# A change to a kernel

A Trainium2 kernel in raw Bass. Each change is traced through the code before it is run; then its result is given, and at the end why.

## The inputs

From the reference program:

~~~python
D_MODEL = 1024
BATCH = 1
SEQ = 512
DEPTH = 1
CHUNK = 64
SB_BLOCK = 128
SB_HEADS = 8
SB_HEAD_DIM = 64
SB_WIDTH = SB_HEADS * SB_HEAD_DIM
RET_HEADS = 8
RET_QK_DIM = 64
RET_V_DIM = 128
RET_QK_WIDTH = RET_HEADS * RET_QK_DIM
RET_V_WIDTH = RET_HEADS * RET_V_DIM
IN_COLS = 3 * SB_WIDTH + 2 * RET_QK_WIDTH + 2 * RET_V_WIDTH
N_BRANCHES = 2
ROPE_BASE = 10000.0
N_GROUPS = 4
EXPERTS_PER_GROUP = 4
N_EXPERTS = N_GROUPS * EXPERTS_PER_GROUP
TOP_K_IN_GROUP = 2
D_FF_EXPERT = 512
EPS = 1e-6
HEAD_DIM = 64
MIX_WIDTH = D_MODEL
N_HEADS_A = (MIX_WIDTH // 2) // HEAD_DIM
N_HEADS_B = (MIX_WIDTH // 2) // HEAD_DIM
D_NOPE = HEAD_DIM
D_ROPE = HEAD_DIM // 2
KV_RANK = 2 * HEAD_DIM
V_DIM = HEAD_DIM
IDX_HEADS = 8
IDX_DIM = HEAD_DIM
TOPK_MAX = 256
Q_BLOCK = 128
DILATED_PATTERNS = ((128, 1), (512, 4), (2048, 16))
CROSS_HEADS = 4
CROSS_HEAD_DIM = D_MODEL // CROSS_HEADS
MEM_TOKENS = 256
D_FF = 4 * D_MODEL
ROPE_THETA = 10000.0
NORM_EPS = 1e-6
_drawn_inputs = setup_inputs
def setup_inputs(seed=0):
    out = dict(first_inputs(seed))
    for name, value in second_inputs(seed + 1).items():
        if name != "x":
            out[name + "_2"] = value
    return out
def setup_inputs(seed=0):
    import zlib
    import numpy as np
    out = dict(_drawn_inputs(seed))
    spreads = {}
    factors = {'b_gate': 3.686,
     'ret_norm_g': 3.066,
     'b_group_router': 3.861,
     'b_expert_router': 4.508,
     'norm_mix_g_2': 3.004,
     'kv_norm_g_2': 8.0,
     'norm_cross_g_2': 8.0,
     'norm_mem_g_2': 8.0,
     'norm_mlp_g_2': 9.664,
     'norm_final_g_2': 7.425}
    for name, (base, spread) in spreads.items():
        noise = np.random.default_rng([zlib.crc32(name.encode()), seed]).standard_normal(out[name].shape)
        drawn = base * np.exp(spread * noise) if base else spread * noise
        out[name] = __import__('jax').numpy.asarray(drawn.astype(out[name].dtype))
    for name, factor in factors.items():
        out[name] = (out[name] * factor).astype(out[name].dtype)
    return out
~~~

## The kernel

This version passes the check below. Parts that the changes do not touch are left out, as marked.

~~~python
import numpy as np
import concourse.bass as bass
from concourse import mybir
F32 = mybir.dt.float32
FR = mybir.dt.float32r
I32 = mybir.dt.int32
U32 = mybir.dt.uint32
ACT = mybir.ActivationFunctionType
ALU = mybir.AluOpType
AX = mybir.AxisListType
P = 128
D = 1024
S = 512
KT = D // P
TB = S // P
HEADS = 8
HD = 64
RV = 128
NG, NE = 4, 16
# ... lines 20 to 30 left out
MOE_RING = 12
MOE_AHEAD = 4
PAIRS = NE // 2
SEG = {512: 0, 384: 512, 128: 896, 256: 1024}
SPAN = 1280
COLS = {}
# ... lines 37 to 59 left out
def build(nc, d, stop=None):
# ... lines 61 to 63 left out
    def sem(name):
        global COUNT
        COUNT+=1
        return nc.alloc_semaphore(name)
# ... lines 68 to 79 left out
    before = at("before", 130, [P, P])
# ... lines 81 to 95 left out
    def load_chunk(sp, c, i=0):
# ... lines 97 to 101 left out
    def split_hi(act, c, tiles_before, i=0, ti=0):
# ... lines 103 to 107 left out
        act.activation(w_hi[c % RING][:, :], raw[c % RING][:, :], ACT.Copy).then_inc(hi_ready, 1)
# ... lines 109 to 125 left out
    def dense_sync(sp, name, after=None):
# ... lines 127 to 134 left out
    def dense_pool(pool, name, after=None, between=None):
# ... lines 136 to 212 left out
    n_squared, n_added, n_summed, n_rooted, n_inverted, n_scaled, n_high, n_low = (
        sem("norm_" + x) for x in ("squared", "added", "summed", "rooted", "inverted", "scaled", "high", "low"))
    norms = {"sums": 0, "all": 0, "split": 0}
    class Norm:
# ... lines 217 to 264 left out
        def act_split(self, act):
            if self.hi is not None:
                for kt in range(KT):
                    act.wait_ge(n_scaled, KT * self.a + kt + 1)
                    act.activation(self.hi[:, kt, :], self.y[kt % 3][:, :], ACT.Copy).then_inc(n_high, 1)
# ... lines 270 to 275 left out
        def add_square(self, dve, kt):
# ... lines 277 to 282 left out
            dve.tensor_tensor(self.sum[:, :], a[:, :], b[:, :], ALU.add).then_inc(n_added, 1)
        def vector_invert(self, dve):
            dve.wait_ge(n_rooted, self.u + 1)
            dve.reciprocal(self.rstd[:, :], self.rms[:, :]).then_inc(n_inverted, 1)
        def vector_split(self, dve, ready=None):
# ... lines 288 to 311 left out
    def link(dve, ins):
        steps["dve"] += 1
        ins.then_inc(dve_step, 1)
        dve.wait_ge(dve_step, steps["dve"])
    def add_residual(dve, name, norm=None):
        t0 = FIRST_TILE[name]
        dve.wait_ge(bank_free, t0 + 4)
        for t in range(KT):
            dve.wait_ge(tile_done, t0 + t + 1)
            dve.tensor_tensor(res[:, t, :], res[:, t, :], psum[:, (t0 + t) % 4, :], ALU.add).then_inc(bank_free, 1)
# ... lines 322 to 345 left out
    with nc.Block() as block:
# ... lines 347 to 372 left out
        def _(act):
# ... lines 374 to 378 left out
            dense_act(act, "sb_q", lambda e, i, j, bank: e.activation(
                sb_q[:, j, :], psum[:, bank, :], ACT.Copy, scale=HD ** -0.5).then_inc(bank_free, 1))
            dense_act(act, "sb_k", lambda e, i, j, bank: e.activation(
                sb_k[:, j, :], psum[:, bank, :], ACT.Copy).then_inc(bank_free, 1))
# ... lines 383 to 394 left out
    Z = [flat[:, 1536 * b:1536 * b + SPAN] for b in range(2)]
    z_done, log1p_steps, l_done, lm_done, c_done, w_done, wm_done, y_done, y_high, y_low = (
        sem("sb_" + n) for n in ("scores", "log1p_steps", "softplus", "masked", "logs", "weights",
# ... lines 398 to 401 left out
    with nc.Block() as block:
        @block.tensor
        def _(pe):
            pe.wait_ge(bank_free, FIRST_TILE["gate_sb"] + 4)
            def scores(h):
# ... lines 407 to 414 left out
            def logs(h):
                pe.wait_ge(lm_done, h + 1)
                for j in range(TB):
                    o, n = span(j)
                    mm = pe.matmul(Z[h % 2][:, o:o + n], neg_tri[:, :], za[h % 2][:, o:o + n],
                                   start=False, stop=True, skip_group_check=True)
                    for j2 in range(j + 1, TB):
                        o2, n2 = span(j2)
                        mm = pe.matmul(Z[h % 2][:, o + n - n2:o + n], neg_ones[:, :], za[h % 2][:, o2:o2 + n2],
# ... lines 424 to 435 left out
            scores(0)
            for h in range(HEADS):
                if h + 1 < HEADS:
                    scores(h + 1)
# ... lines 440 to 444 left out
        def _(dve):
            def softplus(h):
                dve.wait_ge(log1p_steps, 3 * h + 3)
                dve.scalar_tensor_tensor(out=za[h % 2][:, :], in0=Z[h % 2], scalar=0.0, in1=za[h % 2][:, :],
                                         op0=ALU.max, op1=ALU.add).then_inc(l_done, 1)
# ... lines 450 to 459 left out
        def _(act):
            def log1p(h):
# ... lines 462 to 464 left out
                act.activation(za[h % 2][:, :], Z[h % 2], ACT.Abs).then_inc(log1p_steps, 1)
                act.wait_ge(log1p_steps, 3 * h + 1)
                act.activation(za[h % 2][:, :], za[h % 2][:, :], ACT.Exp, scale=-1.0).then_inc(log1p_steps, 1)
                act.wait_ge(log1p_steps, 3 * h + 2)
                act.activation(za[h % 2][:, :], za[h % 2][:, :], ACT.Ln, bias=1.0).then_inc(log1p_steps, 1)
            def weights(h):
# ... lines 471 to 473 left out
                act.activation(zw[h % 2][:, :], Z[h % 2], ACT.Exp).then_inc(w_done, 1)
            def high(p):
                act.wait_ge(y_done, 2 * p + 2)
                act.activation(y_hi[:, p, :], psum[:, 6 + p % 2, :], ACT.Copy).then_inc(y_high, 1)
# ... lines 478 to 487 left out
        def _(pool):
            def mask(buf, done):
                for j in range(TB):
                    o, _ = span(j)
                    ins = pool.affine_select(out=buf[:, o:o + P], in_=buf[:, o:o + P], compare_op=ALU.is_gt, fill=0.0,
                                             base=0, pattern=[[1, P]], channel_multiplier=-1)
                ins.then_inc(done, 1)
# ... lines 495 to 508 left out
    class Rotary:
# ... lines 510 to 542 left out
        def pool(self, pool, name, q, narrow_out=None):
            t = self.t[(self.first[name] + q) % 2]
            pool.wait_ge(bank_free, FIRST_TILE[name] + 2 * q + 2 + 4)
            if narrow_out is not None:
                pool.tensor_tensor(narrow_out, t[0][:, :], t[1][:, :], ALU.add).then_inc(rotated, 2)
            else:
                pool.tensor_tensor(t[0][:, :], t[0][:, :], t[1][:, :], ALU.subtract).then_inc(rotated, 1)
                pool.tensor_tensor(t[2][:, :], t[2][:, :], t[3][:, :], ALU.add).then_inc(rotated, 1)
        def move(self, sp, name, out, q, heads=4):
# ... lines 552 to 567 left out
    def gate_scalar(act):
        dense_act(act, "gate_sb", lambda e, i, j, bank: e.activation(
            gate[:, bass.ds(4 * i + j, 1), :], psum[:, bank:bank + 1, :], ACT.Sigmoid,
            bias=cols[:, bass.ds(4 * i + j + COLS["bgate"], 1)]).then_inc(bank_free, 1))
        for name in ("sb_out", "ret_q", "ret_k"):
            dense_act(act, name)
        dense_act(act, "ret_v", lambda e, i, j, bank: e.activation(
            ret_v[:, j % 4, bass.ds(512 * i + 256 * (j // 4), 256)], psum[:, bank, 0:256], ACT.Copy)
# ... lines 576 to 590 left out
    prod = [at(f"ret_prod{b}", 176 + 5 * b, [P, SPAN]) for b in range(2)]
# ... lines 592 to 595 left out
    rs_done, rp_done, rv_done, rc_done, rsq_done, rm_done, rr_done, ri_done, ry_done = (
        sem("ret_" + n) for n in ("scores", "decayed", "values", "copied", "squared", "summed", "rooted", "inverted",
                                  "normed"))
# ... lines 599 to 605 left out
    def retention_tensor(pe):
        rot1.wait(pe, "ret_k", 1)
        pe.wait_ge(bank_free, FIRST_TILE["ret_g"] + 4)
        def scores(h):
# ... lines 610 to 612 left out
            for j in range(TB):
                o, n = span(j)
                mm = pe.matmul(Z[h % 2][:, o:o + n], ret_k[r:r + HD, h // 2, j * P:(j + 1) * P],
# ... lines 616 to 630 left out
        scores(0)
        for h in range(HEADS):
            if h + 1 < HEADS:
                scores(h + 1)
# ... lines 635 to 638 left out
    def retention_vector(dve):
        def decayed(h):
# ... lines 641 to 644 left out
            for j in range(TB):
                o, n = span(j)
                ins = dve.tensor_tensor(prod[h % 2][:, o:o + n], Z[h % 2][:, o:o + n], dec[h % 2][:, 0:n], ALU.mult)
            ins.then_inc(rp_done, 1)
        def norm(h):
            dve.wait_ge(rr_done, h + 1)
            dve.reciprocal(rq[2][h % 2][:, :], rq[1][h % 2][:, :]).then_inc(ri_done, 1)
# ... lines 652 to 660 left out
    def retention_scalar(act):
        for h in range(HEADS + 1):
            if h < HEADS:
                act.wait_ge(rv_done, h + 1)
                act.activation(ret_y[:, h, :], psum[:, 6 + h % 2, :], ACT.Copy).then_inc(rc_done, 1)
# ... lines 666 to 668 left out
            if h >= 1:
# ... lines 670 to 673 left out
                act.activation(rq[1][g % 2][:, :], psum[:, 6 + g % 2, :], ACT.Sqrt, scale=1.0 / RV, bias=col("eps"))\
# ... lines 675 to 684 left out
    norm_mem = Norm("norm_mem", mem, "mem", 184, n_tok=MEM, hi=m_high, lo=m_low, bank=7, rstd_kb=140, y_kb=141)
# ... lines 686 to 696 left out
    def mix_scalar(act):
        t0, c0 = FIRST_TILE["ret_g"], FIRST_CHUNK["ret_g"]
        norm_mem.act_sum(act, lambda e, kt: e.wait_ge(mem_landed, 16), root=False)
        def high(t):
            act.wait_ge(g_mul, t + 1)
            act.activation(y_hi[:, t, :], g_tmp[t % 4][:, :], ACT.Copy).then_inc(g_hi, 1)
# ... lines 703 to 713 left out
        dense_act(act, "gate_ret", lambda e, i, j, bank: e.activation(
            gate2[:, bass.ds(4 * i + j, 1), :], psum[:, bank:bank + 1, :], ACT.Sigmoid,
            bias=cols[:, bass.ds(4 * i + j + COLS["bgate"] + KT, 1)]).then_inc(bank_free, 1))
        norm_mem.act_root(act)
        t0, c0 = FIRST_TILE["ret_out"], FIRST_CHUNK["ret_out"]
        for t in range(KT):
            act.wait_ge(m_add, t + 1)
            act.activation(x_hi[:, t, :], mix[:, t, :], ACT.Copy).then_inc(m_hi, 1)
# ... lines 722 to 724 left out
    def mix_vector(dve):
# ... lines 726 to 744 left out
        for t in range(KT):
# ... lines 746 to 751 left out
            dve.tensor_tensor(mix[:, t, :], mix[:, t, :], m_tmp[t % 4][:, :], ALU.add).then_inc(m_add, 1)
# ... lines 753 to 813 left out
    b_router, ranks, dest = small("bias", [P, NR]), small("ranks", [P, 36]), small("dest", [P, 2, TB], I32)
# ... lines 815 to 827 left out
    empty = small("empty", [P, LISTS], I32)
    r_in, lg_done, tr_done, tr_read, hn_stored, gdif_done, gexp_done, edif_done, eexp_done, both_done, rank_done, \
        slot_done, slots_zero, slots_full, list_landed = (sem("route_" + n) for n in (
            "in", "logits", "transposed", "rows_read", "rows_stored", "gdif", "gexp", "edif", "eexp", "both", "ranks",
            "slots", "zero", "full", "landed"))
# ... lines 833 to 839 stand in the diff
        pool.tensor_copy(token_col[b][:, :], list_tokens[:, bass.ds(2 * n + b, 1)]).then_inc(col_done, 1)
        pool.wait_ge(col_done, 4 * n + b + 1)
        pool.sem_inc(wait_seen, 1)
        pool.indirect_dma_start(
# ... lines 844 to 853 left out
    with nc.Block() as block:
        @block.sync
        def _(sp):
            for t, n in ((w_router, "w_router"), (b_router, "b_router"), (ranks, "ranks"), (dest, "dest"), (empty, "empty")):
                sp.dma_start(t[tuple([slice(None)] * len(t.shape))], d[n]).then_inc(r_in, 16)
            sp.wait_ge(r_in, 80)
# ... lines 860 to 866 stand in the diff
            sp.wait_ge(bank_free, FIRST_TILE["v_mem"] + KT + 4)
            sp.dma_start(kc_rows, kc_out[:, :, :]).then_inc(kv_moved, 16)
            sp.dma_start(vc_rows, vc_out[:, :, :]).then_inc(kv_moved, 16)
        @block.tensor
# ... lines 871 to 904 left out
        def _(act):
            def rows(q):
                for half in range(2):
# ... lines 908 to 910 left out
                    act.activation(hn_tok[q % 2][:, half * 512:(half + 1) * 512], psum[:, 4 + half, :], ACT.Copy)\
# ... lines 912 to 916 left out
            dense_act(act, "k_mem", lambda e, i, j, bank: e.activation(
                kc_out[:, 4 * i + j, :], psum[:, bank, 0:MEM], ACT.Copy).then_inc(bank_free, 1), between=lambda: rows(0))
# ... lines 919 to 925 left out
            dense_act(act, "v_mem", lambda e, i, j, bank: e.activation(
                vc_out[:, j % 2, bass.ds(512 * i + 256 * (j // 2), 256)], psum[:, bank, 0:256], ACT.Copy)
# ... lines 928 to 930 left out
        def _(dve):
            def first_best(values, top, eq, order, otop, one, nth, n):
                link(dve, dve.tensor_reduce(top, values, AX.X, ALU.max))
                link(dve, dve.tensor_tensor(eq[:, :, :], values, wide(top, [P, TB, n], 2), ALU.is_equal))
                link(dve, dve.tensor_tensor(order[:, :, :], eq[:, :, :], wide(nth, [P, TB, n], 1), ALU.mult))
                link(dve, dve.tensor_reduce(otop[:, :], order[:, :, :], AX.X, ALU.max))
# ... lines 937 to 941 left out
            link(dve, dve.tensor_tensor(lg[:, :, :], psum[:, 6, 0:TB * NR].rearrange("p (q n) -> p q n", n=NR), wide(b_router[:, :], [P, TB, NR], 1), ALU.add))
# ... lines 943 to 945 left out
            link(dve, dve.tensor_scalar(gpen[:, :, :], goh[:, :, :], BIG, -BIG, ALU.mult, ALU.add))
# ... lines 947 to 950 left out
            for q in range(TB):
                ins = dve.tensor_tensor(ml4[:, q], ml4[:, q], wide(gpen[:, q, :], [P, NG, 4], 2), ALU.add)
            link(dve, ins)
            first_best(ml[:, :, :], best[:, 0, :], eeq, eord, etop, eoh[:, 0], ranks[:, NG:NG + NE], NE)
            link(dve, dve.scalar_tensor_tensor(out=ml[:, :, :], in0=eoh[:, 0], scalar=-2 * BIG, in1=ml[:, :, :],
                                               op0=ALU.mult, op1=ALU.add))
            first_best(ml[:, :, :], best[:, 1, :], eeq, eord, etop, eoh[:, 1], ranks[:, NG:NG + NE], NE)
            dve.tensor_tensor(edif[:, :], best[:, 1, :], best[:, 0, :], ALU.subtract).then_inc(edif_done, 1)
            dve.tensor_tensor(both[:, :, :], eoh[:, 0], eoh[:, 1], ALU.add).then_inc(both_done, 1)
            for k in range(2):
                ins = dve.tensor_tensor(pick[:, k], eoh[:, k], wide(ranks[:, NG + NE:NG + 2 * NE], [P, TB, NE], 1), ALU.mult)
            link(dve, ins)
            for k in range(2):
                ins = dve.tensor_reduce(eid[:, k, :], pick[:, k], AX.X, ALU.add)
            link(dve, ins)
            dve.wait_ge(rank_done, 1)
            for k in range(2):
                ins = dve.tensor_tensor(pick[:, k], psum[:, 6, 0:TB * NE].rearrange("p (q e) -> p q e", e=NE),
                                        eoh[:, k], ALU.mult)
            link(dve, ins)
            for k in range(2):
                ins = dve.tensor_reduce(rank[:, k, :], pick[:, k], AX.X, ALU.add)
            link(dve, ins)
            link(dve, dve.tensor_scalar(w1[:, :, :], rank[:, :, :], float(P), None, ALU.is_ge))
            for n in (2, 3):
                src, dst = (w1, window) if n == 2 else (window, w1)
                link(dve, dve.scalar_tensor_tensor(out=dst[:, :, :], in0=rank[:, :, :], scalar=float(n * P),
                                                   in1=src[:, :, :], op0=ALU.is_ge, op1=ALU.add))
            link(dve, dve.tensor_scalar(slot_f[:, :, :], rank[:, :, :], float(LISTS), None, ALU.mult))
            link(dve, dve.scalar_tensor_tensor(out=slot_f[:, :, :], in0=w1[:, :, :], scalar=float(NE - P * LISTS),
                                               in1=slot_f[:, :, :], op0=ALU.mult, op1=ALU.add))
            link(dve, dve.tensor_tensor(slot_f[:, :, :], slot_f[:, :, :], eid[:, :, :], ALU.add))
            dve.tensor_copy(slot_i[:, :, :], slot_f[:, :, :]).then_inc(slot_done, 1)
            link(dve, dve.tensor_reduce(cmax[:, :], psum[:, 7, 0:NE], AX.X, ALU.max))
            link(dve, dve.tensor_scalar(rounds[:, :], cmax[:, :], float(P + 1), 1.0, ALU.is_ge, ALU.add))
            for n in (2, 3):
                link(dve, dve.scalar_tensor_tensor(out=rounds[:, :], in0=cmax[:, :], scalar=float(n * P + 1),
                                                   in1=rounds[:, :], op0=ALU.is_ge, op1=ALU.add))
            link(dve, dve.tensor_copy(rounds_i[:, :], rounds[:, :]))
            dve.wait_ge(gexp_done, 1)
            link(dve, dve.tensor_reduce(gsum[:, :], gexp[:, :, :], AX.X, ALU.add))
            link(dve, dve.reciprocal(pg[:, :], gsum[:, :]))
            dve.wait_ge(eexp_done, 1)
            link(dve, dve.tensor_scalar(eden[:, :], eexp[:, :], 1.0, None, ALU.add))
            link(dve, dve.reciprocal(einv[:, :], eden[:, :]))
# ... lines 996 to 1030 left out
    def expert_loop(eng, body):
        n_rounds = rounds_of(eng)
        with eng.Fori(0, n_rounds) as r:
            with eng.Fori(0, PAIRS) as i:
                body(r * PAIRS + i, i, r)
        return n_rounds
    with nc.Block() as block:
        @block.sync
        def _(sp):
            sp.wait_ge(kv_moved, 32)
            sp.wait_ge(credits, 1)
            def body(n, i, r):
# ... lines 1043 to 1056 stand in the diff
            def body(n, i, r):
                for b in range(2):
                    pool.wait_ge(tr[1], 2 * n + b + 1)
                    pool.sem_inc(wait_seen, 1)
                    pool.tensor_copy(row_col[b][:, :], list_rows[:, bass.ds(2 * n + b, 1)]).then_inc(col_done, 1)
# ... lines 1062 to 1072 left out
            n_rounds = expert_loop(pool, body)
            for b in range(2):
                pool.wait_ge(xg_landed[b], n_rounds * (16 * PAIRS) + 16)
                pool.sem_inc(wait_seen, 1)
        @block.tensor
        def _(pe):
            pe.sem_inc(moe_used, MOE_RING)
# ... lines 1080 to 1088 left out
                    for k in range(4):
                        mm = pe.transpose(psum[:, 6 + half, k * P:(k + 1) * P],
                                          xg[b][:, (4 * half + k) * P:(4 * half + k + 1) * P], ident[:, :])
                    mm.then_inc(tr[half], 1)
# ... lines 1093 to 1100 stand in the diff
                        mm.then_inc(moe_used, 1)
                mm.then_inc(moe_used, 1)
            def hidden_t(n, b):
                pe.wait_ge(h_ready, 2 * n + b + 1)
                pe.wait_ge(ht_read, 2 * n + b + 1)
                for k in range(4):
                    mm = pe.transpose(psum[:, 6, k * P:(k + 1) * P], hid[b][:, k * P:(k + 1) * P], ident[:, :])
                mm.then_inc(ht_done, 1)
# ... lines 1109 to 1116 stand in the diff
                                   ring[8 + 2 * b + k // 2][:, (k % 2) * D + half * 512:(k % 2) * D + half * 512 + 512],
                                   start=(k == 0), stop=(k == 3))
                if half == 0:
                    mm.then_inc(yy_done, 1)
# ... lines 1121 to 1144 left out
        def _(act):
            def rows_t(n, b):
                act.wait_ge(tr[0], 2 * n + b + 1)
                act.activation(xt[b][:, 0:4, :].rearrange("p k n -> p (k n)"), psum[:, 6, :], ACT.Copy)\
                   .then_inc(tr_ev[0], 1)
            def body(n, i, r):
                for b in range(2):
                    act.wait_ge(moe_used, MOE_RING * (n + 1) + 4 * b + 4)
                    act.activation(hid[b][:, :], psum[:, 2 * b, :], ACT.Silu).then_inc(silu_done, 1)
                for b in range(2):
                    for half in range(2):
# ... lines 1156 to 1160 left out
                        else:
                            act.wait_ge(moe_used, MOE_RING * (n + 1) + 2 * b + 10)
                        act.activation(yo[b][:, half * 512:half * 512 + 512], psum[:, 4 + half, :], ACT.Copy)\
# ... lines 1164 to 1195 left out
    norm3 = Norm("norm3", res, g12, 154, hi=x_hi, lo=x_lo, y_kb=164, sums=False)
    norm3.rstd = r12
    with nc.Block() as block:
# ... lines 1199 to 1205 left out
        def _(dve):
            def add(n):
# ... lines 1208 to 1210 left out
                dve.tensor_tensor(r4, r4, psum[:, 1 + n % 4, :].rearrange("p (k n) -> p k n", n=P), ALU.add)\
# ... lines 1212 to 1214 left out
            for q in range(TB):
# ... lines 1216 to 1218 left out
                dve.scalar_tensor_tensor(out=ysum[:, q, :], in0=yrow[1][q][:, :], scalar=gates2[:, 1, q:q + 1],
                                         in1=ysum[:, q, :], op0=ALU.mult, op1=ALU.add).then_inc(ys2, 1)
                if q >= 1:
                    add(2 * q - 2)
                    add(2 * q - 1)
            add(6)
            add(7)
            dve.wait_ge(eroot, 1)
            link(dve, dve.reciprocal(r1[:, :], erms[:, :]))
# ... lines 1228 to 1231 left out
            link(dve, dve.reciprocal(r2[:, :], erms[:, :]))
# ... lines 1233 to 1243 left out
        def _(act):
# ... lines 1245 to 1254 left out
            act.activation(erms[:, :], psum[:, 5, :], ACT.Sqrt, scale=1.0 / D, bias=col("eps")).then_inc(eroot, 1)
            act.wait_ge(esum_done, 1)
            act.activation(erms[:, :], esum[:, :], ACT.Sqrt, scale=1.0 / D, bias=col("eps")).then_inc(eroot, 1)
# ... lines 1258 to 1286 left out
    bias = at("kept_bias", 178, [P, SPAN])
# ... lines 1288 to 1303 left out
    INDEX = [(qt, h, SEG[P * (qt + 1)], P * (qt + 1)) for qt in range(1, TB) for h in range(HEADS)]
    names = ("q_idx", "k_idx", "ckv_wi", "q_nope", "q_rope", "k_rope", "q_b", "k_b", "v_b")
    def project_sync(sp):
        sp.dma_start(w_uk[:, :, :], d["w_uk"]).then_inc(proj_in, 16)
        o = SEG[P]
        sp.dma_start(bias[:, o:o + P], d["causal"][:, o:o + P]).then_inc(proj_in, 16)
# ... lines 1310 to 1312 left out
    def project_gpsimd(pool):
# ... lines 1314 to 1316 left out
        for qt in range(1, TB):
            o = SEG[P * (qt + 1)] + P * qt
            pool.wait_ge(li_added, HEADS * qt)
            pool.affine_select(out=bias[:, o:o + P], in_=bias[:, o:o + P], compare_op=ALU.is_ge, fill=-BIG,
# ... lines 1321 to 1327 left out
    def project_scalar(act):
# ... lines 1329 to 1333 left out
        act.activation(c_kv[:, :], psum[:, t0 % 4, :], ACT.Copy)
        act.activation(kv_sq[:, :], psum[:, t0 % 4, :], ACT.Square).then_inc(bank_free, 1)
        act.wait_ge(tile_done, t0 + 2)
        act.activation(w_eff[:, :, :].rearrange("p q h -> p (q h)"), psum[:, (t0 + 1) % 4, 0:TB * HEADS], ACT.Copy,
                       scale=HEADS ** -0.5 * HD ** -0.5).then_inc(bank_free, 1)
        split_hi(act, FIRST_CHUNK["ckv_wi"] + 2, t0 + 2)
        act.wait_ge(kv_summed, 1)
        act.activation(kv_rms[:, :], psum[:, 4, :], ACT.Sqrt, scale=1.0 / P, bias=col("eps")).then_inc(kv_rooted, 1)
# ... lines 1342 to 1347 left out
        dense_act(act, "q_nope", lambda e, i, j, bank: e.activation(
            qn[:, j, :], psum[:, bank, :], ACT.Copy).then_inc(bank_free, 1))
        act.wait_ge(ct_done, 1)
        act.activation(c_tok[:, :, :].rearrange("p q c -> p (q c)"), psum[:, 7, :], ACT.Copy).then_inc(ct_read, 1)
        for h in range(HEADS):
            act.wait_ge(ql_done, h + 1)
            act.activation(q_lat[:, h, :], psum[:, 4 + h % 4, :], ACT.Copy).then_inc(ql_read, 1)
        for name in ("q_rope", "k_rope", "q_b", "k_b"):
            dense_act(act, name)
        dense_act(act, "v_b", lambda e, i, j, bank: e.activation(
            v_b[:, j % 4, 256 * (j // 4):256 * (j // 4) + 256], psum[:, bank, 0:256], ACT.Copy).then_inc(bank_free, 1))
    def project_vector(dve):
        norm3.vector_split(dve, ready=lambda: None)
        rot2.vector(dve, "q_idx", 2)
        for kt in range(KT):
# ... lines 1363 to 1366 left out
        dve.reciprocal(kv_rstd[:, :], kv_rms[:, :]).then_inc(kv_inverted, 1)
# ... lines 1368 to 1371 left out
        for u, (qt, h, o, n) in enumerate(INDEX):
            dve.wait_ge(li_relu, u + 1)
            if h == 0:
                dve.tensor_scalar(bias[:, o:o + n], relu[u % 2][:, 0:n], w_eff[:, qt, h:h + 1], None, ALU.mult)\
                   .then_inc(li_added, 1)
            else:
                dve.wait_ge(li_added, u)
                dve.scalar_tensor_tensor(out=bias[:, o:o + n], in0=relu[u % 2][:, 0:n],
                                         scalar=w_eff[:, qt, h:h + 1], in1=bias[:, o:o + n],
                                         op0=ALU.mult, op1=ALU.add).then_inc(li_added, 1)
        def keep_eight(qt):
            o, n = SEG[P * (qt + 1)], P * (qt + 1)
            link(dve, dve.max(top8[:, :], bias[:, o:o + n]))
            link(dve, dve.match_replace(bias[:, o:o + n], top8[:, :], bias[:, o:o + n], -3e38))
        rounds8 = [qt for qt in range(1, TB) for _ in range(TOPK // 8)]
# ... lines 1387 to 1390 left out
        for k, turn in enumerate(turns8):
            upto = len(rounds8) * (5, 8, 10, 12)[k] // 12
            for qt in rounds8[done:upto]:
                keep_eight(qt)
            done = upto
            turn()
        for qt in rounds8[done:]:
            keep_eight(qt)
        link(dve, dve.tensor_scalar(bias[:, 0:SEG[P]], bias[:, 0:SEG[P]], -2e38, -BIG, ALU.is_gt, ALU.mult))
        o = SEG[2 * P]
        link(dve, dve.tensor_scalar(bias[:, o:o + 2 * P], bias[:, o:o + 2 * P], -2e38, -BIG, ALU.is_gt, ALU.mult))
    def project_tensor(pe):
# ... lines 1403 to 1409 left out
        for kt in range(KT):
# ... lines 1411 to 1429 left out
        for u, (qt, h, o, n) in enumerate(INDEX):
# ... lines 1431 to 1433 left out
            mm = pe.matmul(psum[:, 4 + u % 4, 0:n], q_i[r:r + HD, h // 2, qt * P:(qt + 1) * P],
# ... lines 1435 to 1455 left out
    A_HEADS = 2 * HEADS
    score = [at(f"score{b}", 48 + 5 * b, [P, SPAN]) for b in range(2)]
    prob_t = [at(f"prob_t{b}", 58 + 5 * b, [P, SPAN]) for b in range(2)]
    dil_bias = at("dil_bias", 68, [P, SPAN])
    o_lat = [at(f"o_lat{b}", 73 + 2 * b, [P, S]) for b in range(2)]
# ... lines 1461 to 1468 stand in the diff
        sp.dma_start(w_uv[:, :, :], d["w_uv"]).then_inc(a_in, 16)
        sp.dma_start(dil_bias[:, :], d["dil_bias"]).then_inc(a_in, 16)
    def attend_tensor(pe):
        def scores(h):
            if h >= 2:
                pe.wait_ge(t_read, h - 1)
            for qt in reversed(range(TB)):
                n = P * (qt + 1)
                o = SEG[n]
                out, q = Z[h % 2][:, o:o + n], slice(qt * P, (qt + 1) * P)
# ... lines 1479 to 1481 left out
                else:
                    r, g = HD * (h % 2), h % HEADS // 2
                    parts = [(q_b[r:r + HD, g, q], k_b[r:r + HD, g, 0:n])]
                for k, (lhs, rhs) in enumerate(parts):
# ... lines 1486 to 1492 stand in the diff
                    src = SEG[P * (qt + 1)] + P * j
                    dst = o + P * (qt - j)
                    mm = pe.transpose(Z[h % 2][:, dst:dst + P], score[h % 2][:, src:src + P], ident[:, :])
            mm.then_inc(t_done, 1)
        def values(h):
            r = HD * (h % 2)
            pe.wait_ge(t_read, h + 1)
            if h < HEADS:
                if h >= 1:
                    pe.wait_ge(ol_read, h)
                out = psum[:, 6, :]
            else:
                out = psum[r:r + HD, 7, :]
                if h % 2 == 0:
                    pe.wait_ge(av_low, h // 2)
# ... lines 1508 to 1512 left out
            mm.then_inc(ol_done if h < HEADS else av_done, 1)
        def from_latents(h):
            r = HD * (h % 2)
            pe.wait_ge(ol_read, h + 1)
            if h == 0:
                pe.wait_ge(a_in, 32)
            if h % 2 == 0 and h >= 2:
                pe.wait_ge(av_low, h // 2)
            pe.matmul(psum[r:r + HD, 7, :], w_uv[:, h, :], o_lat[h % 2][:, :], start=True, stop=True)\
              .then_inc(av_done, 1)
# ... lines 1523 to 1525 left out
        scores(0)
        for h in range(A_HEADS + 1):
            if h + 1 < A_HEADS:
                scores(h + 1)
            if h < A_HEADS:
# ... lines 1531 to 1535 left out
    def attend_vector(dve):
        def low(p):
            dve.wait_ge(av_high, p + 1)
            dve.tensor_tensor(y_lo[:, p, :], psum[:, 7, :], y_hi[:, p, :].bitcast(F32), ALU.subtract)\
               .then_inc(av_low, 1)
        def softmax(h):
            b = h % 2
            scale = (HD + 32) ** -0.5 if h < HEADS else HD ** -0.5
            dve.wait_ge(s_done, h + 1)
            if h >= 2:
                dve.wait_ge(t_done, h - 1)
            if h == 0:
# ... lines 1548 to 1573 stand in the diff
                low(h // 2 - 1)
        low(A_HEADS // 2 - 1)
    def attend_scalar(act):
        def high(p):
            act.wait_ge(av_done, 2 * p + 2)
            act.activation(y_hi[:, p, :], psum[:, 7, :], ACT.Copy).then_inc(av_high, 1)
# ... lines 1580 to 1591 stand in the diff
                act.wait_ge(ol_done, min(h - 1, HEADS))
            if h - 2 >= HEADS:
                act.wait_ge(av_done, h - 1)
            act.activation(prob_t[h % 2][:, :], Z[h % 2], ACT.Copy).then_inc(t_read, 1)
        def copy_latents(h):
            act.wait_ge(ol_done, h + 1)
            if h >= 2:
                act.wait_ge(av_done, h - 1)
# ... lines 1600 to 1605 stand in the diff
            if 1 <= h <= HEADS:
                copy_latents(h - 1)
            if h + 1 < A_HEADS:
                exp(h + 1)
# ... lines 1610 to 1615 stand in the diff
            project_sync(sp)
            attend_sync(sp)
# ... lines 1618 to 1623 stand in the diff
            attend_scalar(act)
        @block.vector
        def _(dve):
            project_vector(dve)
# ... lines 1628 to 1634 left out
    norm_cross = Norm("norm_cross", res, "cross", 160, hi=x_hi, lo=x_lo, bank=4)
    norm_mlp = Norm("norm_mlp", res, "mlp", 160, hi=x_hi, lo=x_lo, bank=4)
# ... lines 1637 to 1643 left out
    cs_done, cs_max, cs_exp, cs_norm, ct_done2, ct_read2, cv_done, cv_high, cv_low = (
        sem("cross_" + n) for n in ("scores", "max", "exp", "normed", "probs_t", "probs_t_read", "values",
                                    "values_high", "values_low"))
    with nc.Block() as block:
# ... lines 1648 to 1659 left out
        def _(act):
            residual_act(act, "out2", norm_cross)
            norm_cross.act_split(act)
            dense_act(act, "q_cross", lambda e, i, j, bank: e.activation(
                qc[:, bass.ds(4 * i + j, 1), :], psum[:, bank:bank + 1, :], ACT.Copy).then_inc(bank_free, 1))
            def exp(h):
                act.wait_ge(cs_max, h + 1)
                for q in range(TB):
                    ins = act.activation(cs[h % 2][:, q, :], flat[:, 1024 * (h % 2) + 256 * q:1024 * (h % 2) + 256 * (q + 1)],
                                         ACT.Exp, bias=cnm[h % 2][:, q:q + 1], scale=CH_DIM ** -0.5,
                                         accum_out=csm[h % 2][:, q:q + 1])
                ins.then_inc(cs_exp, 1)
            def copy_t(h):
# ... lines 1673 to 1675 left out
                act.activation(ct[h % 2][:, :, :].rearrange("p m n -> p (m n)"), flat[:, 2048:3072], ACT.Copy)\
                   .then_inc(ct_read2, 1)
            def high(t):
                act.wait_ge(cv_done, t + 1)
                act.activation(y_hi[:, t, :], psum[:, 6 + t % 2, :], ACT.Copy).then_inc(cv_high, 1)
            exp(0)
            for h in range(CH_HEADS):
                if h + 1 < CH_HEADS:
                    exp(h + 1)
# ... lines 1685 to 1689 left out
        def _(dve):
            add_residual(dve, "out2", norm_cross)
            norm_cross.vector_split(dve)
            def top(h):
                b = h % 2
                dve.wait_ge(cs_done, h + 1)
                link(dve, dve.tensor_reduce(cmx[b][:, :], flat[:, 1024 * b:1024 * b + 1024]
                                            .rearrange("p (q n) -> p q n", n=MEM), AX.X, ALU.max))
                dve.tensor_scalar(cnm[b][:, :], cmx[b][:, :], -CH_DIM ** -0.5, None, ALU.mult).then_inc(cs_max, 1)
            def normalise(h):
                b = h % 2
                dve.wait_ge(cs_exp, h + 1)
                link(dve, dve.reciprocal(cin[b][:, :], csm[b][:, :]))
                dve.tensor_tensor(cs[b][:, :, :], cs[b][:, :, :], wide(cin[b][:, :], [P, TB, MEM], 2), ALU.mult)\
                   .then_inc(cs_norm, 1)
# ... lines 1705 to 1709 left out
            for h in range(CH_HEADS):
                if h + 1 < CH_HEADS:
                    top(h + 1)
                normalise(h)
# ... lines 1714 to 1720 left out
        def _(pe):
# ... lines 1722 to 1726 left out
            def scores(h):
# ... lines 1728 to 1754 left out
            scores(0)
            for h in range(CH_HEADS):
                if h + 1 < CH_HEADS:
                    scores(h + 1)
# ... lines 1759 to 1863 left out
def _layout(v):
# ... lines 1865 to 1898 left out
    gu = np.concatenate([ge, ue], axis=1).reshape(PAIRS, 8, P, CHUNK_COLS)
    w_moe = np.concatenate([gu, de.reshape(PAIRS, 4, P, CHUNK_COLS)], axis=1)
# ... lines 1901 to 1916 left out
    decay = np.exp(log_gamma[:, None, None] * dist) * seen * HD ** -0.5
# ... lines 1918 to 1920 left out
    dil_bias = np.zeros((P, SPAN))
    causal = np.zeros((P, SPAN))
    for q in range(TB):
        n = P * (q + 1)
        dil_bias[:, SEG[n]:SEG[n] + n] = dil[q * P:(q + 1) * P, :n]
        causal[:, SEG[n]:SEG[n] + n] = np.where(rel[q * P:(q + 1) * P, :n] >= 0, 0, -BIG)
    wuk, wuv = a["w_uk_2"][0], a["w_uv_2"][0]
    small = np.concatenate([a["w_group_router"][0], a["w_expert_router"][0]], axis=1)
    return {
        "x": np.ascontiguousarray(a["x"][0].T.reshape(KT, P, S).transpose(1, 0, 2)),
        "mem": np.ascontiguousarray(a["mem_2"][0].T.reshape(KT, P, MEM).transpose(1, 0, 2)),
        "w_dense": w_dense, "w_moe": np.ascontiguousarray(w_moe[:, MOE_AHEAD:]),
        "w_moe_ahead": np.roll(w_moe[:, :MOE_AHEAD], -1, axis=0), "cols": np.ascontiguousarray(params),
# ... lines 1934 to 1942 left out
        "decay": decay.astype(f32), "dil_bias": dil_bias.astype(f32), "causal": causal.astype(f32),
# ... lines 1944 to 1961 left out
~~~

## The check

Each version is built for the chip and then run in the instruction-level simulator with its race detector on. The run must end, and the outputs must be finite and agree with the reference within bounds. A version can fail by a data race, a semaphore race, a deadlock, NaN or inf, wrong values, a read of memory that it has not written, or a refusal by the build. The simulator fills memory that was never written with NaN and refuses most reads of bytes that still belong to an earlier tile. The race detector takes semaphore waits and drains, with what follows from them, as order. Queue order serves between TensorE's matmuls and transposes, except in the row-tile case below; on another engine it does not order a compute instruction's write after an earlier compute instruction's read, whatever the distance. It also counts as data races, when nothing orders them, two engines on one PSUM bank and 32-partition quadrant, reads included; two matmuls from different row tiles of one tiling mode into one bank and quadrant; and two Pool instructions in which different Q7 cores both read or both write the same 16 partitions, the cores being counted from each operand's start partition. A wait on an engine's compute instruction covers its earlier compute instructions. Most reads of SBUF or PSUM bytes last written under another tensor's name are refused, padding included.

## Change 1, to the kernel above

~~~diff
--- before.py
+++ after.py
@@ -833,7 +833,7 @@
     hn_half = [sem(f"route_rows_stored{b}") for b in range(2)]
     ring = [at(f"moe_w{s}", (48 + 8 * s) if s < 8 else (144 + 8 * (s - 8)), [P, CHUNK_COLS]) for s in range(MOE_RING)]
     xg = [at(f"moe_x{b}", 176 + 4 * b, [P, D]) for b in range(2)]
-    moe_landed = [sem(f"moe_landed{s}") for s in range(MOE_RING)]
+    moe_landed = [sem(f"moe_landed{s}") for s in range(MOE_RING // 2)]
     xg_landed = [sem(f"moe_x_landed{b}") for b in range(2)]
     col_done, wait_seen, tokens_ready = sem("moe_column"), sem("moe_wait_seen"), sem("route_tokens")
     def gather(pool, n, b):
@@ -860,7 +860,7 @@
             sp.dma_start(slots.rearrange("(p l) o -> p (l o)", p=P), empty[:, :]).then_inc(slots_zero, 16)
             dense_sync(sp, "k_mem")
             for s in range(MOE_AHEAD):
-                sp.dma_start(ring[s][:, :], d["w_moe_ahead"][PAIRS - 1, s]).then_inc(moe_landed[s], 16)
+                sp.dma_start(ring[s][:, :], d["w_moe_ahead"][PAIRS - 1, s]).then_inc(moe_landed[s // 2], 16)
             sp.wait_ge(slots_full, 16 * 2 * TB)
             sp.dma_start(list_rows[:, :], slots.rearrange("(p l) o -> p (l o)", p=P)).then_inc(list_landed, 16)
             dense_sync(sp, "v_mem")
@@ -1043,14 +1043,14 @@
                 for s in range(MOE_AHEAD, MOE_RING):
                     sp.wait_ge(moe_used, MOE_RING * n + s + 1)
                     sp.dma_start(ring[s][:, :], d["w_moe"][bass.ds(i, 1), s - MOE_AHEAD].rearrange("a p n -> p (a n)"))\
-                      .then_inc(moe_landed[s], 16)
+                      .then_inc(moe_landed[s // 2], 16)
                 for s in range(MOE_AHEAD):
                     sp.wait_ge(moe_used, MOE_RING * n + MOE_RING + s + 1)
                     sp.dma_start(ring[s][:, :], d["w_moe_ahead"][bass.ds(i, 1), s].rearrange("a p n -> p (a n)"))\
-                      .then_inc(moe_landed[s], 16)
+                      .then_inc(moe_landed[s // 2], 16)
             n_rounds = expert_loop(sp, body)
-            for s in range(MOE_AHEAD):
-                sp.wait_ge(moe_landed[s], n_rounds * (16 * PAIRS) + 16)
+            for s in range(MOE_AHEAD // 2):
+                sp.wait_ge(moe_landed[s], n_rounds * (32 * PAIRS) + 32)
                 sp.sem_inc(wait_seen, 1)
         @block.gpsimd
         def _(pool):
@@ -1093,8 +1093,8 @@
             def project(n, b, m):
                 for kt in range(KT):
                     s = 4 * b + 2 * m + kt // 4
-                    if kt % 4 == 0:
-                        pe.wait_ge(moe_landed[s], 16 * n + 16)
+                    if kt == 0:
+                        pe.wait_ge(moe_landed[s // 2], 32 * n + 32)
                     mm = pe.matmul(psum[:, 2 * b + m, :], xt[b][:, kt, :],
                                    ring[s][:, (kt % 4) * FF:(kt % 4 + 1) * FF], start=(kt == 0), stop=(kt == KT - 1))
                     if kt == 3:
@@ -1109,8 +1109,7 @@
             def down(n, b, half):
                 if half == 0:
                     pe.wait_ge(ht_read, 2 * n + b + 2)
-                    pe.wait_ge(moe_landed[8 + 2 * b], 16 * n + 16)
-                    pe.wait_ge(moe_landed[9 + 2 * b], 16 * n + 16)
+                    pe.wait_ge(moe_landed[4 + b], 32 * n + 32)
                 pe.wait_ge(yy_read, 4 * n + 2 * b + half + 1)
                 for k in range(4):
                     mm = pe.matmul(psum[:, 4 + half, :], hidt[b][:, k, :],
@@ -1461,8 +1460,9 @@
     smax, snmax, ssum, sinv = ([at(f"{n}{b}", 77 + (4 * i + b) / 32, [P, TB]) for b in range(2)]
                                for i, n in enumerate(("smax", "snmax", "ssum", "sinv")))
     w_uv = at("w_uv", 144, [P, HEADS, HD])
-    a_in, s_done, s_read, s_exp, s_norm, t_done, t_read, ol_done, ol_read, av_done, av_high, av_low = (
-        sem("att_" + n) for n in ("in", "scores", "scores_read", "exp", "normed", "probs_t", "probs_t_read", "latents",
+    a_in, s_done, s_read, s_exp, s_inv, s_norm, s_norm_act, s_norm_pool, t_done, t_read, ol_done, ol_read, av_done, av_high, av_low = (
+        sem("att_" + n) for n in ("in", "scores", "scores_read", "exp", "inverted", "normed", "normed_act",
+                                  "normed_pool", "probs_t", "probs_t_read", "latents",
                                   "latents_read", "values", "values_high", "values_low"))
     def attend_sync(sp):
         sp.wait_ge(tile_done, FIRST_TILE["out2"])
@@ -1486,7 +1486,8 @@
                     mm = pe.matmul(out, lhs, rhs, start=(k == 0 and qt != 0), stop=(k == len(parts) - 1), skip_group_check=True)
             mm.then_inc(s_done, 1)
         def transposes(h):
-            pe.wait_ge(s_norm, h + 1)
+            for ready in (s_norm, s_norm_act, s_norm_pool):
+                pe.wait_ge(ready, h + 1)
             for j in range(TB):
                 o, n = span(j)
                 for qt in range(j, TB):
@@ -1548,26 +1549,30 @@
                 dve.wait_ge(proj_in, 32)
             if h == HEADS:
                 dve.wait_ge(a_in, 32)
-            link(dve, dve.tensor_tensor(score[b][:, :], Z[b], (bias if h < HEADS else dil_bias)[:, :], ALU.add))
-            for qt in range(TB):
-                n = P * (qt + 1)
-                ins = dve.tensor_reduce(smax[b][:, qt:qt + 1], score[b][:, SEG[n]:SEG[n] + n], AX.X, ALU.max)
-            link(dve, ins)
-            dve.tensor_scalar(snmax[b][:, :], smax[b][:, :], -scale, None, ALU.mult).then_inc(s_read, 1)
+            for lo, hi, blocks in ((0, S, (3,)), (S, SPAN, (0, 1, 2))):
+                link(dve, dve.tensor_tensor(score[b][:, lo:hi], Z[b][:, lo:hi], (bias if h < HEADS else dil_bias)[:, lo:hi],
+                                            ALU.add))
+                for qt in blocks:
+                    n = P * (qt + 1)
+                    ins = dve.tensor_reduce(smax[b][:, qt:qt + 1], score[b][:, SEG[n]:SEG[n] + n], AX.X, ALU.max)
+                link(dve, ins)
+                dve.tensor_scalar(snmax[b][:, blocks[0]:blocks[-1] + 1], smax[b][:, blocks[0]:blocks[-1] + 1], -scale, None,
+                                  ALU.mult).then_inc(s_read, 1)
         def normalise(h):
             b = h % 2
             dve.wait_ge(s_exp, h + 1)
-            link(dve, dve.reciprocal(sinv[b][:, :], ssum[b][:, :]))
-            for qt in range(TB):
+            dve.reciprocal(sinv[b][:, :], ssum[b][:, :]).then_inc(s_inv, 1)
+            dve.wait_ge(s_inv, h + 1)
+            for qt in range(2):
                 n = P * (qt + 1)
                 ins = dve.tensor_scalar(score[b][:, SEG[n]:SEG[n] + n], score[b][:, SEG[n]:SEG[n] + n],
                                         sinv[b][:, qt:qt + 1], None, ALU.mult)
             ins.then_inc(s_norm, 1)
         softmax(0)
         for h in range(A_HEADS):
+            normalise(h)
             if h >= HEADS + 3 and h % 2 == 1:
                 low(h // 2 - 1)
-            normalise(h)
             if h + 1 < A_HEADS:
                 softmax(h + 1)
             if 3 <= h < HEADS + 3 and h % 2 == 1:
@@ -1580,12 +1585,19 @@
         def exp(h):
             b = h % 2
             scale = (HD + 32) ** -0.5 if h < HEADS else HD ** -0.5
-            act.wait_ge(s_read, h + 1)
-            for qt in range(TB):
+            act.wait_ge(s_read, 2 * h + 1)
+            for qt in reversed(range(TB)):
+                if qt == TB - 2:
+                    act.wait_ge(s_read, 2 * h + 2)
                 n = P * (qt + 1)
                 ins = act.activation(score[b][:, SEG[n]:SEG[n] + n], score[b][:, SEG[n]:SEG[n] + n], ACT.Exp,
                                      bias=snmax[b][:, qt:qt + 1], scale=scale, accum_out=ssum[b][:, qt:qt + 1])
             ins.then_inc(s_exp, 1)
+        def normalise(h):
+            b, n, o = h % 2, S, SEG[S]
+            act.wait_ge(s_inv, h + 1)
+            act.activation(score[b][:, o:o + n], score[b][:, o:o + n], ACT.Copy, scale=sinv[b][:, 3:4])\
+               .then_inc(s_norm_act, 1)
         def copy_t(h):
             act.wait_ge(t_done, h + 1)
             if h >= 2:
@@ -1600,6 +1612,7 @@
             act.activation(o_lat[h % 2][:, :], psum[:, 6, :], ACT.Copy).then_inc(ol_read, 1)
         exp(0)
         for h in range(A_HEADS):
+            normalise(h)
             if h >= HEADS + 3 and h % 2 == 1:
                 high(h // 2 - 1)
             copy_t(h)
@@ -1610,6 +1623,12 @@
             if 3 <= h < HEADS + 3 and h % 2 == 1:
                 high(h // 2 - 1)
         high(A_HEADS // 2 - 1)
+    def attend_gpsimd(pool):
+        for h in range(A_HEADS):
+            b, n, o = h % 2, 3 * P, SEG[3 * P]
+            pool.wait_ge(s_inv, h + 1)
+            pool.tensor_scalar(score[b][:, o:o + n], score[b][:, o:o + n], sinv[b][:, 2:3], None, ALU.mult)\
+                .then_inc(s_norm_pool, 1)
     with nc.Block() as block:
         @block.sync
         def _(sp):
@@ -1618,6 +1637,7 @@
         @block.gpsimd
         def _(pool):
             project_gpsimd(pool)
+            attend_gpsimd(pool)
         @block.scalar
         def _(act):
             project_scalar(act)
~~~

### Trace

1. The hunks, in order.
- `moe_landed` shrinks from 12 semaphores to 6.
- The four ahead preloads increment `moe_landed[s // 2]`.
- The loop DMAs do the same, and the closing SP waits become two, at `n_rounds * (32 * PAIRS) + 32`.
- `project` waits once, at kt 0, for `32 * n + 32`.
- `down` waits on `moe_landed[4 + b]`.
- `s_inv`, `s_norm_act` and `s_norm_pool` are added.
- `transposes` waits on three semaphores.
- `softmax` works in two pieces, columns 0:512 and 512:1280, with two `s_read` increments per head.
- DVE `normalise` covers blocks 0 and 1 only and comes before `low`.
- `exp` runs blocks 3, 2, 1, 0 with two waits.
- ACT normalises block 3.
- A new `attend_gpsimd` normalises block 2.

2. Index map of the ring. Project (b, m) uses slots 4b+2m and 4b+2m+1. The first is even, so `s // 2` at kt 0 names the semaphore of both slots. Down uses 8+2b and 9+2b, and (8+2b)//2 = 4+b. The largest index is 5, inside 6.

3. Counts for slots 0 and 1. The preload gives 32. Trip 0 waits for 32. The reload of slot 0 waits `moe_used >= 12n + 12 + 0 + 1`, which is 13 at n=0. PE starts at 12 and reaches 13 only at kt 3 of project(0,0,0), which follows the wait for 32. Could the slot 0 reload stand in for an unfinished slot 1? No: it is issued after the pair wait has passed. Trip 1 waits 64, exactly the 4 DMAs issued. At n=7 the wait is 256, the sum of 16 DMAs. The DMA page of the Trainium skill warns that two in-flight DMAs sharing a semaphore can satisfy an intermediate count. Each wait here asks for the full total of everything that can have been issued, so no partial count serves.

4. Slots 4 and 5 at n=0 have SP waits of 5 and 6, met by the initial 12. PE waits 32. At n=1 SP waits 17 and 18, reached after project(0,1,0) has used them. Slots 8 and 9: trip 1 waits 21 and 22, after down of trip 0, whose `half == 0` wait took both. The release lines of down are left out, but their count is untouched and ACT's `2 * b + 10` agrees with it.

5. Can the earlier wait for the odd slot deadlock? Slot 1 for trip n+1 is issued at 12n+14, which is PE's own use in trip n. It never depends on trip n+1. The final SP value with one round is 8·32+32 = 288: preload 2·16 plus 8·2·16. It matches. `wait_seen` gains two fewer increments; no printed line waits on it.

6. Softmax, piece 1. The addition writes score[0:512] and is linked, the reduction writes smax[3] and is linked, then snmax[3] increments `s_read` to 2h+1. `SEG[512]` is 0, so the block is wholly in the piece. Piece 2 holds SEG 512, 896 and 1024, lengths 384, 128 and 256, ending at 1280. The slice 0:3 of smax is written by three reductions before the link, whose wait covers the earlier ones.

7. Exp. The wait at 2h+1 guards block 3 and 2h+2 guards blocks 2, 1, 0. At h=0 these are 1 and 2, at h=15 they are 31 and 32, out of 16·2 = 32 increments. Does ACT's in-place block 3 collide with DVE piece 2? Score columns are disjoint, as are snmax[3] and snmax[0:3]. DVE's read of block 3 by the reduction finished at its link. ACT touches no PSUM in `exp`.

8. The reciprocal left `link`. DVE waits `s_inv >= h+1` next, so its read of sinv is ordered. `steps["dve"]` counts only emitted links, so its later targets stay right.

9. ACT block 3. The same-engine read after the exp write needs more than queue order. `s_inv` was raised after DVE's `wait_ge(s_exp, h + 1)`, on ACT's last exp, which covers block 3's exp. The chain closes it. Pool block 2 rests on the same chain. Pool reads and writes SBUF only, at full partitions from partition 0, so each Q7 core keeps its own 16. A `[P,1]` scale on ACT is an operand form the ScalarE page allows; `sinv[b][:, 2:3]` on Pool is the usual pointer scalar, already used by `tensor_scalar` on DVE.

10. Reuse two heads later.
- score[b]: softmax(h) waits `t_done >= h - 1`; PE raised it after all three normalise waits for h-2, so DVE, ACT and Pool accesses are all behind it.
- sinv[b]: the same chain covers Pool and DVE reads, and ACT's read is also behind `s_exp`.
- ssum[b]: exp(h) follows `s_read`, which DVE raises after passing its `s_inv` wait for h-2.
- snmax and smax: exp(h-2) reads snmax and DVE waited `s_exp` for it; smax's reader is covered by the same `s_exp`, since ACT waited for `s_read`.

11. PE overwriting Z[h%2]: transposes(h) waits `s_norm`, an instruction after both Z reads on DVE, so bank access by DVE has ended. ACT and Pool read only SBUF score there. Banks 3b to 3b+2 stay separate for the other parity.

12. Deadlock by hand.
- h=0: ACT exp(0), then normalise(0) waits `s_inv` 1; DVE softmax(0), wait `s_exp` 1, reciprocal. It moves.
- h=4: DVE has softmax(4), low(0), normalise(4). ACT has exp(4), high(0), normalise(4). High(0) precedes ACT's new wait, so low(0) is released before it.
- h=11: DVE normalise(11), low(4), softmax(12); ACT normalise(11), high(4), copy_t(11), exp(12). The reciprocal needs only exp(11), issued in trip 10. Low(4) needs high(4), which needs `av_done` 10 from heads 0 to 9. PE's loop order is partly left out, but moving low behind normalise frees transposes(11), and values(10) waiting `av_low` 5 still receives it.
- h=15: normalise, high(6), copy_t(15), then high(7) against low(7). No new cycle.

13. Bank 7 under the moved low: low(p) still waits `av_high` p+1, and PE's next even head waits `av_low`. ACT's next high waits `av_done`, which is behind that. No overlap arises.

14. Coverage: DVE blocks 0 and 1, Pool 2, ACT 3; each is scaled once with its own sinv column. PE reads after all three waits.

15. Weighing. No fault was found. The riskiest new access is Pool's and ACT's in-place write of score, closed ahead by `s_inv` after `s_exp`, and behind by `for ready in (s_norm, s_norm_act, s_norm_pool)` with `t_done`. The shared landing semaphores are closed by `32 * n + 32` being the full issued total. The remaining doubt is in lines left out and in the builder accepting the new operand forms. The forecast is a pass.

Verdict before the run: it passes the check (chance of passing: 88 in 100).

### Result

The version passed the check.

## Why change 1 passed

A near version deadlocked:

~~~text
DeadlockException: Deadlock detected!
simulate(): machine quiescent with 16 timeline(s) still parked — deadlock:
  core 0 I-5659: parked on SemWait { wait: SyncWait { sync_type: semaphore, id: 229, ant_name: Some("att_inverted"), wait_mode: sem_ge_imm, wait_value: Some(12), wait_reg: None }, receive_overhead_ns: 35 }
  core 0 I-6009: parked on SemWait { wait: SyncWait { sync_type: semaphore, id: 229, ant_name: Some("att_inverted"), wait_mode: sem_ge_imm, wait_value: Some(12), wait_reg: None }, receive_overhead_ns: 8 }
[cut]
~~~

From that version to this one:

~~~diff
--- before.py
+++ after.py
@@ -1550,10 +1550,13 @@
             if h == HEADS:
                 dve.wait_ge(a_in, 32)
-            link(dve, dve.tensor_tensor(score[b][:, :], Z[b], (bias if h < HEADS else dil_bias)[:, :], ALU.add))
-            for qt in range(TB):
-                n = P * (qt + 1)
-                ins = dve.tensor_reduce(smax[b][:, qt:qt + 1], score[b][:, SEG[n]:SEG[n] + n], AX.X, ALU.max)
-            link(dve, ins)
-            dve.tensor_scalar(snmax[b][:, :], smax[b][:, :], -scale, None, ALU.mult).then_inc(s_read, 1)
+            for lo, hi, blocks in ((0, S, (3,)), (S, SPAN, (0, 1, 2))):
+                link(dve, dve.tensor_tensor(score[b][:, lo:hi], Z[b][:, lo:hi], (bias if h < HEADS else dil_bias)[:, lo:hi],
+                                            ALU.add))
+                for qt in blocks:
+                    n = P * (qt + 1)
+                    ins = dve.tensor_reduce(smax[b][:, qt:qt + 1], score[b][:, SEG[n]:SEG[n] + n], AX.X, ALU.max)
+                link(dve, ins)
+                dve.tensor_scalar(snmax[b][:, blocks[0]:blocks[-1] + 1], smax[b][:, blocks[0]:blocks[-1] + 1], -scale, None,
+                                  ALU.mult).then_inc(s_read, 1)
         def normalise(h):
             b = h % 2
@@ -1568,7 +1571,7 @@
         softmax(0)
         for h in range(A_HEADS):
+            normalise(h)
             if h >= HEADS + 3 and h % 2 == 1:
                 low(h // 2 - 1)
-            normalise(h)
             if h + 1 < A_HEADS:
                 softmax(h + 1)
@@ -1583,6 +1586,8 @@
             b = h % 2
             scale = (HD + 32) ** -0.5 if h < HEADS else HD ** -0.5
-            act.wait_ge(s_read, h + 1)
-            for qt in range(TB):
+            act.wait_ge(s_read, 2 * h + 1)
+            for qt in reversed(range(TB)):
+                if qt == TB - 2:
+                    act.wait_ge(s_read, 2 * h + 2)
                 n = P * (qt + 1)
                 ins = act.activation(score[b][:, SEG[n]:SEG[n] + n], score[b][:, SEG[n]:SEG[n] + n], ACT.Exp,
~~~

The riskiest place is trip 11, the first in which `high` and `low` stand at the top of the loop. ACT runs `normalise(11)`, which waits `s_inv` for 12, and only then `high(4)`. DVE's `low(4)` waits `av_high` for 5, which `high(4)` raises. The DVE order therefore has to put `normalise(h)` first: its reciprocal needs only `s_exp` 12, raised by `exp(11)`, which ACT issued in trip 10. Then `s_inv` reaches 12, ACT goes on to `high(4)`, and `low(4)` follows.

In the near version DVE ran `low(h // 2 - 1)` before `normalise(h)`. DVE waited on `av_high` 5 while ACT waited on `s_inv` 12, and each held what the other needed. The message shows two instructions parked on `att_inverted` at `wait_value: Some(12)`; they are likely ACT's `normalise(11)` and Pool's block 2, since the DVE wait is not among the printed lines.

The kernel before the change had `low` first too, but ACT had no wait on DVE's reciprocal there, so `high(4)` was free to run. The deciding rule, that an engine meets its waits in program order, is read from the code and agrees with the message. The split softmax is not needed to break the cycle. On a chip the same cyclic waits would hang; not run.

The trace in hindsight. The forecast was right. Step 12 decided it: it set DVE's "normalise(11), low(4), softmax(12)" beside ACT's "normalise(11), high(4)" and closed the cycle with "The reciprocal needs only exp(11), issued in trip 10". Recounted, `av_done` 10 for `high(4)`, `av_low` 5 for `values(10)`, the 32 `s_read` increments and the final 288 all hold. Steps 4 and 12 leaned in part on left-out lines, the `down` releases and PE's loop order. The pass settles for the simulator both of these, and the build's acceptance of the ACT and Pool scale operands.

To carry over. When work moved to another engine adds a wait on a value that a first engine produces, compare both loops trip by trip, above all where a conditional step changes place, and check that the producer raises the value before it waits for anything that the waiting engine issues later.
